# A change to a kernel

A Trainium2 kernel in Tile for eight cores. Each change is traced through the code before it is run; then its result is given, and at the end why.

## The inputs

From the reference program:

~~~python
D_MODEL = 1024
BATCH = 1
SEQ = 512
DEPTH = 1
RET_HEADS = 8
RET_DK = 64
RET_DV = 128
DN_HEADS = 8
DN_DK = 128
DN_DV = 128
CHUNK = 128
SHORT_CONV = 4
FFN_CONV = 3
D_FF = 2816
ROPE_BASE = 10000.0
EPS = 1e-6
GN_EPS = 1e-5
RET_QK = RET_HEADS * RET_DK
RET_V = RET_HEADS * RET_DV
DN_QK = DN_HEADS * DN_DK
DN_V = DN_HEADS * DN_DV
SPLITS = (RET_QK, RET_QK, RET_V, RET_V, DN_QK, DN_QK, DN_V, DN_V, DN_HEADS, DN_HEADS, D_MODEL, D_MODEL)
D_IN = sum(SPLITS)
DN_CONV_CH = 2 * DN_QK + DN_V
kernel_name = "retention_gated_deltanet_convffn_hybrid"
_drawn_inputs = setup_float32
def setup_float32(seed: int = 0) -> dict:
    key = jax.random.key(0)
    ks = jax.random.split(key, 20)
    f32 = jnp.float32
    nrm = lambda k, shape, s: jax.random.normal(k, shape, f32) * s
    dt = jnp.exp(jax.random.uniform(ks[6], (DEPTH, DN_HEADS), f32, np.log(1e-3), np.log(1e-1)))
    return {
        "x": jax.random.normal(ks[0], (BATCH, SEQ, D_MODEL), f32),
        "g_mix": 1.0 + nrm(ks[1], (DEPTH, D_MODEL), 0.05),
        "w_in": nrm(ks[2], (DEPTH, D_MODEL, D_IN), D_MODEL ** -0.5),
        "ret_norm_g": 1.0 + nrm(ks[3], (DEPTH, RET_V), 0.05),
        "dn_conv_w": nrm(ks[4], (DEPTH, SHORT_CONV, DN_CONV_CH), SHORT_CONV ** -0.5),
        "dn_a_log": jnp.log(jax.random.uniform(ks[5], (DEPTH, DN_HEADS), f32, 1.0, 16.0)),
        "dn_dt_bias": dt + jnp.log(-jnp.expm1(-dt)),
        "dn_norm_g": 1.0 + nrm(ks[7], (DEPTH, DN_DV), 0.05),
        "w_ret_br": nrm(ks[8], (DEPTH, RET_V, D_MODEL), RET_V ** -0.5),
        "w_dn_br": nrm(ks[9], (DEPTH, DN_V, D_MODEL), DN_V ** -0.5),
        "w_o": nrm(ks[10], (DEPTH, D_MODEL, D_MODEL), D_MODEL ** -0.5),
        "g_ffn": 1.0 + nrm(ks[11], (DEPTH, D_MODEL), 0.05),
        "w_up": nrm(ks[12], (DEPTH, D_MODEL, 2 * D_FF), D_MODEL ** -0.5),
        "ffn_conv_w": nrm(ks[13], (DEPTH, FFN_CONV, 2 * D_FF), FFN_CONV ** -0.5),
        "ffn_conv_b": nrm(ks[14], (DEPTH, 2 * D_FF), 0.01),
        "w_down": nrm(ks[15], (DEPTH, D_FF, D_MODEL), D_FF ** -0.5),
        "g_final": 1.0 + nrm(ks[16], (D_MODEL,), 0.05),
    }
def setup_float32(seed=0):
    import zlib
    import numpy as np
    out = dict(_drawn_inputs(seed))
    spreads = {}
    factors = {'ret_norm_g': 3.634, 'dn_norm_g': 3.374, 'ffn_conv_b': 8.0}
    for name, (base, spread) in spreads.items():
        noise = np.random.default_rng([zlib.crc32(name.encode()), seed]).standard_normal(out[name].shape)
        drawn = base * np.exp(spread * noise) if base else spread * noise
        out[name] = __import__('jax').numpy.asarray(drawn.astype(out[name].dtype))
    for name, factor in factors.items():
        out[name] = (out[name] * factor).astype(out[name].dtype)
    return out
def setup_inputs():
    return {k: jnp.asarray(v).astype(jnp.bfloat16) for k, v in setup_float32(0).items()}
~~~

## The kernel

This version passes the check below. Parts that the changes do not touch are left out, as marked.

~~~python
import numpy as np
import ml_dtypes
import concourse.bass as bass
from concourse import mybir
BF = mybir.dt.bfloat16
F32 = mybir.dt.float32
ACTF = mybir.ActivationFunctionType
ALU = mybir.AluOpType
NPB = ml_dtypes.bfloat16
T = 512
D = 1024
C = 128
NCH = 4
EPS = 1e-6
GN_EPS = 1e-5
FF = 2816
FFC = FF // 8
FTILES = [(0, 128), (128, 128), (256, 96)]
GROUPS = [list(range(8))]
def input_shard_spec():
    return {"w_down": (None, ("core_a", "core_b", "hbm"), None)}
def _consts():
    i = np.arange(128)
    ident = np.eye(128)
    sel = np.zeros((128, 4, 64))
    j = np.arange(64)
    for half in range(2):
        sel[64 * half + j, 2 * half, j] = 1.0
        sel[64 * half + j, 2 * half + 1, (j + 32) % 64] = 1.0
    sel = sel.reshape(128, 256)
    tri = (i[None, :] >= i[:, None]).astype(np.float64)
    tri_after = (i[None, :] < i[:, None]).astype(np.float64)
    up_incl = np.where(i[None, :] >= i[:, None], 0.0, -1e30)
    up_strict = np.where(i[None, :] > i[:, None], 0.0, -1e30)
    lo_strict_pos = -up_strict.T
    def blk(s):
        return i // s
    bd = (blk(16)[:, None] == blk(16)[None, :]).astype(np.float64)
    offs = []
    for s in (16, 32, 64):
        same = blk(2 * s)[:, None] == blk(2 * s)[None, :]
        offs.append((same & (blk(s)[:, None] < blk(s)[None, :])).astype(np.float64))
    cb = np.concatenate([ident, np.ones((128, 128)), tri, tri_after, up_incl, up_strict, lo_strict_pos, bd, *offs, sel], axis=1)
    return cb.astype(np.float32).astype(NPB)
def _head_tables():
    i = np.arange(128, dtype=np.float64)
    t = np.arange(T, dtype=np.float64)
    inv = 10000.0 ** (-np.arange(0, 64, 2, dtype=np.float64) / 64)
    ang = t[None, :] * inv[:, None]
    cos = np.concatenate([np.cos(ang), np.cos(ang)], axis=0)
    sin = np.concatenate([np.sin(ang), -np.sin(ang)], axis=0)
    tabs = []
    for h in range(8):
        lg = np.log(1.0 - 2.0 ** (-5.0 - h))
        xi = np.exp(lg * (t % 128 + 1.0))[None, :]
        c2 = np.concatenate([cos * xi, cos * 64.0 ** -0.5], axis=0)
        s2 = np.concatenate([sin * xi, sin * 64.0 ** -0.5], axis=0)
        dm = np.where(i[None, :] >= i[:, None], np.exp(-lg * (i[:, None] + 1.0)), 0.0)
        zeta = np.exp(lg * (127.0 - i))[:, None]
        cd = np.full((128, 1), np.exp(lg * 128))
        tabs.append(np.concatenate([c2, s2, dm, zeta, cd], axis=1))
    return np.stack(tabs).reshape(8 * 128, -1).astype(np.float32)
HT_W = 512 * 2 + 128 + 2
def kernel(tc, ins, outs):
    nc = tc.nc
    V, S, P, PE, SY = nc.vector, nc.scalar, nc.gpsimd, nc.tensor, nc.sync
    pid = SY.partition_id()
    pid_g = P.partition_id()
    x = ins["x"][0]
    w_in = ins["w_in"][0]
    cb_d = nc.inline_tensor(_consts(), name="cbt")
    ht_d = nc.inline_tensor(_head_tables(), name="htt")
    out = outs[0][0]
    with tc.sbuf_pool(name="sb", bufs=1) as sb, tc.psum_pool(name="ps", bufs=5) as psp, tc.psum_pool(name="psf", bufs=3) as psf, tc.manual_schedule(engines={mybir.EngineType.PE, mybir.EngineType.Activation}):
        def ps(name, shape=(128, 512), dt=F32):
            return psp.tile(list(shape), dt, name=name, tag="ps")
        def pf_(name, shape=(128, 512), dt=F32):
            return psf.tile(list(shape), dt, name=name, tag="psf")
        def t_(name, shape, dt=BF, tag=None):
            return sb.tile(list(shape), dt, name=name, tag=tag or name)
        xs = t_("xs", [128, 4, D])
        wt = {}
        for n in ("dk", "dq", "dv", "rqk", "rv", "rg", "dz", "gr", "gd"):
            wt[n] = t_("w_" + n, [128, 8, 128])
        wba = t_("wba", [128, 8, 2])
        cb = t_("cb", [128, 13 * 128])
# ... lines 87 to 98 left out
        def win(off, width):
            return w_in[:, bass.ds(pid * width + off, width)].rearrange("(k p) c -> p k c", p=128)
        xr = x.rearrange("(t p) d -> p t d", p=128)
        S.preload_act_table_set("natural_log_exp_and_others")
        S.dma_start(out=rowG[:], in_=ins["g_mix"][0].rearrange("(k p) -> k p", p=128))
        S.dma_start(out=cb[:, 0:256], in_=cb_d[:, 0:256])
        for t in range(4):
            SY.dma_start(out=xs[:, t, :], in_=xr[:, t, :])
        P.dma_start(out=rowC[:], in_=ins["dn_conv_w"][0].rearrange("k (j h c) -> k j h c", j=3, h=8)[:, :, bass.ds(pid_g, 1), :])
        P.dma_start(out=sc2[:, 0:1], in_=ins["dn_a_log"][0:1, bass.ds(pid_g, 1)].broadcast_to([128, 1]))
        P.dma_start(out=sc2[:, 1:2], in_=ins["dn_dt_bias"][0:1, bass.ds(pid_g, 1)].broadcast_to([128, 1]))
        SY.dma_start(out=cb[:, 256:], in_=cb_d[:, 256:])
        SY.dma_start(out=wba[:, :, 0:1], in_=w_in[:, bass.ds(pid + 7176, 1)].rearrange("(k p) c -> p k c", p=128))
        SY.dma_start(out=wba[:, :, 1:2], in_=w_in[:, bass.ds(pid + 7168, 1)].rearrange("(k p) c -> p k c", p=128))
        SY.dma_start(out=wt["dk"][:], in_=win(4096, 128))
        SY.dma_start(out=wt["dq"][:], in_=win(3072, 128))
        SY.dma_start(out=wt["dv"][:], in_=win(5120, 128))
        P.dma_start(out=rowB[0:1, :], in_=ins["ret_norm_g"][0:1, bass.ds(pid_g * 128, 128)])
        P.dma_start(out=rowB[1:2, :], in_=ins["dn_norm_g"][0:1, :])
        P.dma_start(out=rowB[2:10, :], in_=ins["g_ffn"][0].rearrange("(k p) -> k p", p=128))
        P.dma_start(out=rowB[10:18, :], in_=ins["g_final"].rearrange("(k p) -> k p", p=128))
# ... lines 120 to 131 left out
        for hf in range(2):
# ... lines 133 to 139 left out
        ident, onesb, tri, tri_after, mUi, mUs, mLs, mBD, mO0, mO1, mO2, _s0, _s1 = (cb[:, 128 * n:128 * n + 128] for n in range(13))
# ... lines 141 to 143 left out
        for e in (EPS, EPS * 128.0, GN_EPS):
            epst[e] = t_(f"eps{len(epst)}", [128, 1], F32)
            V.memset(epst[e][:], e)
        def rsq(dst, src, tmp, scale, eps):
            S.activation(tmp, src, ACTF.Ln, scale=scale, bias=epst[eps][0:tmp.shape[0]])
            S.activation(dst, tmp, ACTF.Exp, scale=-0.5)
        def load_lnexp():
            S.preload_act_table_set("natural_log_exp_and_others")
        def load_silu():
            S.preload_act_table_set("silu_and_others")
        def b4(m):
            return m.unsqueeze(1).broadcast_to([128, 4, 128])
        def c4(tl):
            return tl.rearrange("p (c i) -> p c i", c=4)
# ... lines 158 to 162 left out
        r_d = t_("r_d", [128, 8, 64])
        def a2a(cc, dst, src, k):
            inc = cc.remote_dma_broadcast_einops(dst, src, remote_sem=cc.sems[k], rearrange="R p S f -> S p R f")
            cc.wait_inc(cc.sems[k], inc, acquire=[dst])
        with tc.collective(replica_groups=GROUPS, shared_outs=[r_g[0][:], r_g[1][:], r_r[:], r_d[:]], sems=4) as cc:
            uT = t_("uT", [128, 8, T])
# ... lines 169 to 175 left out
            def warm(n):
                p = pf_("warm")
                for _ in range(n):
                    PE.matmul(p[:], wz[:, 0:128], wz[:], start=True, stop=True)
            warm(9)
            def sumsq(t):
                jk = sb.tile([128, D], BF, name="jk", tag=f"jk{t % 2}")
                if t % 2 == 0:
                    S.activation(jk[:], xs[:, t, :], ACTF.Square, accum_out=ss[t][:])
                else:
                    V.scalar_tensor_tensor(jk[:], xs[:, t, :], 1.0, xs[:, t, :], ALU.mult, ALU.mult, accum_out=ss[t][:])
            def xnorm(t):
                rsq(rs[t][:], ss[t][:], rs[t][:], 1.0 / D, EPS)
                V.tensor_scalar(xn[:, t, :], xs[:, t, :], rs[t][:], None, ALU.mult)
# ... lines 190 to 200 left out
            for h in range(2):
# ... lines 202 to 208 left out
                for pt, k0, k1, act_ in pts:
                    for k in range(k0, k1):
# ... lines 211 to 213 left out
                        else:
                            V.tensor_scalar(dst, pt[:, k - k0, :], parG[:, k:k + 1], None, ALU.mult)
            def projT(w, name, pool=ps):
                p = pool(name)
                for k in range(8):
                    PE.matmul(p[:], w(k), uT[:, k, :], start=(k == 0), stop=(k == 7))
                return p
            pzz = pf_("pzz", [128, 2, 4])
            def zz(c):
                for k in range(8):
                    PE.matmul(pzz[:, :, c], uT[:, k, c * 128:(c + 1) * 128], wba[:, k, :], start=(k == 0), stop=(k == 7))
# ... lines 225 to 235 left out
            xp = {}
            def conv_in(n, p, copy):
                xp[n] = t_("xp_" + n, [128, 3 + T])
                P.memset(xp[n][:, 0:3], 0.0)
                copy(xp[n][:, 3:], p[:])
# ... lines 241 to 262 left out
            V.tensor_copy(hl[:, 0], gl[:])
            V.tensor_tensor(hl[:, 1], gl[:], hl[:, 0], ALU.subtract)
            V.tensor_scalar(nhl[:], hl[:], -1.0, None, ALU.mult)
            y = {}
            def cs(c):
                return slice(c * 128, (c + 1) * 128)
            def g_conv(n, pool=ps):
                pcv = pool("pcv")
                for k in range(4):
                    PE.matmul(pcv[:], dgs[n, k][:], xp[n][:, k:k + T], start=(k == 0), stop=(k == 3))
                    yield .263
                y[n] = t_("y_" + n, [128, T])
                if n != "dv":
                    S.activation(y[n][:], pcv[:], ACTF.Silu)
                else:
                    xp["pcv"] = pcv
            def run(g):
                for _ in g:
                    pass
            conv_in("dq", p_dq, V.tensor_copy)
            load_silu()
            run(g_conv("dk"))
            run(g_conv("dq"))
            load_lnexp()
            def rowc(p, s, w, c, rhs, **kw):
                PE.matmul(p[:, cs(c)], hl[:, s, w, c:c + 1].broadcast_to([128, 128]), rhs, **kw)
            pc = pf_("pc", [128, 5, 4])
            for s in range(2):
                PE.matmul(pc[:, 4, :], tri, nhl[:, s, 0, :], start=(s == 0), stop=(s == 1))
            for s in range(2):
                PE.matmul(pc[:, 0, :], tri_after, hl[:, s, 0, :], start=(s == 0), stop=(s == 1))
            for s in range(2):
                PE.matmul(pc[:, 1, :], tri, hl[:, s, 0, :], start=(s == 0), stop=False)
                PE.matmul(pc[:, 1, :], ident, hl[:, s, 1, :], start=False, stop=(s == 1))
            for s in range(2):
                PE.matmul(pc[:, 2, :], ident, hl[:, s, 1, :], start=(s == 0), stop=(s == 1))
            for s in range(2):
                PE.matmul(pc[:, 3, :], onesb, hl[:, s, 0, :], start=(s == 0), stop=(s == 1))
            pcs = t_("pcs", [128, 5, 4], F32)
            V.tensor_copy(pcs[:], pc[:])
            def decay(p, dst, mask):
                for c in range(4):
                    V.scalar_tensor_tensor(dst[:, cs(c)], p[:, cs(c)], pcs[:, 4, c:c + 1], mask, ALU.add, ALU.add)
                S.activation(dst[:], dst[:], ACTF.Exp)
            pGb = pf_("pGb")
            for c in range(4):
                for s in range(2):
                    rowc(pGb, s, 1, c, ident, start=(s == 0), stop=False)
                    rowc(pGb, s, 0, c, tri, start=False, stop=(s == 1))
            ones_q = t_("ones_q", [128, 128])
            P.memset(ones_q[:], 128.0)
            def l2_sum(n, ones):
                sq = t_("sq_" + n, [128, T], tag="sq" + n)
                V.tensor_tensor(sq[:], y[n][:], y[n][:], ALU.mult)
                p = ps("pl2")
                PE.matmul(p[:], ones, sq[:], start=True, stop=True)
                return p
            def l2_fin(n, p, eps):
                e = t_("e_" + n, [128, T], F32, tag={"dk": "jk1", "dq": "jk0"}[n])
                r = t_("r_" + n, [128, T])
                rsq(r[:], p[:], e[:], 1.0, eps)
                V.tensor_tensor(y[n][:], y[n][:], r[:], ALU.mult)
                return y[n]
            pk = l2_sum("dk", onesb)
            pq = l2_sum("dq", ones_q[:])
            p_dv = projT(lambda k: wt["dv"][:, k, :], "pj")
            kT = l2_fin("dk", pk, EPS)
            LTb = t_("LTb", [128, T], F32)
            decay(pGb, LTb, mUs)
            qT = l2_fin("dq", pq, EPS * 128.0)
            cols = t_("cols", [128, 4, 4], F32)
            S.activation(cols[:], pcs[:, 0:4, :], ACTF.Exp)
            conv_in("dv", p_dv, S.copy)
            def tp4(src, pool=ps):
                p = pool("ptp", [128, 4, 128], BF)
                for c in range(4):
                    PE.transpose(p[:, c, :], src[:, c * 128:(c + 1) * 128], ident)
                return p
            def bc(col):
                return col.unsqueeze(2).broadcast_to([128, 4, 128])
            R = {}
            parB = t_("parB", [128, 18], F32)
            def g_mm(p, w):
                for k in range(8):
                    PE.matmul(p[:], wt[w][:, k, :], uT[:, k, :], start=(k == 0), stop=(k == 7))
                    yield .263
            def f_par():
                pp = pf_("ppB", [128, 18], BF)
                PE.transpose(pp[:], rowB[:], ident[0:18, 0:18])
                V.tensor_copy(parB[:], pp[:])
                yield .1
            def f_rqk():
                p = pf_("prq")
                yield from g_mm(p, "rqk")
                R["tc"] = t_("tc", [128, T])
                R["ts"] = t_("ts", [128, T])
                V.tensor_tensor(R["tc"][:], p[:], ht[:, 0:512], ALU.mult)
                V.tensor_tensor(R["ts"][:], p[:], ht[:, 512:1024], ALU.mult)
            def f_rot(n, h, eng):
                p = pf_("prot", [64, T])
                PE.matmul(p[:], sel[:, 2 * h, :], R["tc"][:], start=True, stop=False)
                yield .263
                PE.matmul(p[:], sel[:, 2 * h + 1, :], R["ts"][:], start=False, stop=True)
                yield .263
                R[n] = t_(n, [64, T])
                eng(R[n][:], p[:])
            def f_decay():
                p = pf_("pG")
                for c in range(4):
                    for s in range(2):
                        rowc(p, s, 0, c, tri, start=(s == 0), stop=(s == 1))
                    yield .13
                R["eG"] = t_("eG", [128, T], F32)
                S.activation(R["eG"][:], p[:], ACTF.Exp)
                R["LT"] = t_("LT", [128, T], F32)
                decay(p, R["LT"], mUi)
            def f_rv():
                p = pf_("prv", [128, 4, 128])
                for t in range(4):
                    for k in range(8):
                        PE.matmul(p[:, t, :], uT[:, k, t * 128:(t + 1) * 128], wt["rv"][:, k, :], start=(k == 0), stop=(k == 7))
                        yield .066
                mu = t_("mu", [128, 4], F32)
                V.reduce_sum(mu[:], p[:], axis=mybir.AxisListType.X)
                V.tensor_scalar(mu[:], mu[:], 1.0 / 128, None, ALU.mult)
                R["rv"] = t_("rv", [128, 4, 128])
                V.tensor_tensor(R["rv"][:], p[:], bc(mu[:]), ALU.subtract)
            def f_kz():
                p = pf_("pkz", [128, 4, 64], BF)
                for c in range(4):
                    PE.transpose(p[:, c, :], R["rk"][:, cs(c)], ident[0:64, 0:64])
                    yield .06
                R["kz"] = t_("kz", [128, 4, 64])
                S.activation(R["kz"][:], p[:], ACTF.Copy, scale=ht[:, 1152:1153])
            def f_sc():
                p = pf_("psc")
                for c in range(4):
                    PE.matmul(p[:, cs(c)], R["rk"][:, cs(c)], R["rq"][:, cs(c)], start=True, stop=True)
                    yield .066
                R["sc"] = t_("sc", [128, T])
                V.tensor_tensor(c4(R["sc"][:]), c4(p[:]), b4(ht[:, 1024:1152]), ALU.mult)
            def f_st():
                p = pf_("pSr", [64, 3, 128])
                Sr = [None]
                for c in range(3):
                    PE.matmul(p[:, c, :], R["kz"][:, c, :], R["rv"][:, c, :], start=True, stop=True)
                    yield .066
                for c in range(3):
                    s = t_(f"Sr{c}", [64, 128])
                    if c == 0:
                        V.tensor_copy(s[:], p[:, 0, :])
                    else:
                        V.scalar_tensor_tensor(s[:], Sr[c][:], ht[0:64, 1153:1154], p[:, c, :], ALU.mult, ALU.add)
                    Sr.append(s)
                R["Sr"] = Sr
            def f_pr():
                p = pf_("pr")
                for c in range(4):
                    PE.matmul(p[:, cs(c)], R["rv"][:, c, :], R["sc"][:, cs(c)], start=True, stop=(c == 0))
                    if c:
                        PE.matmul(p[:, cs(c)], R["Sr"][c][:], R["rq"][:, cs(c)], start=False, stop=True)
                    yield .13
                R["pr"] = p
            def f_gate(n, g):
                p = pf_("pz")
                yield from g_mm(p, n)
                R[n] = t_("zs_" + n, [128, T])
                S.activation(R[n][:], p[:], ACTF.Silu)
            def finish(p, zg, g, eps, dst, name, pool):
                sq = t_("fsq_" + name, [128, T], tag={"r": "sqdk", "d": "sqdq"}[name])
                S.activation(sq[:], p[:], ACTF.Square)
                pn = pool("pn")
                PE.matmul(pn[:], onesb, sq[:], start=True, stop=True)
                yield .263
                r = t_("fr_" + name, [128, T], F32, tag={"r": "w_dk", "d": "w_dq"}[name])
                m = t_("fm_" + name, [128, T])
                V.scalar_tensor_tensor(m[:], p[:], parB[:, g:g + 1], zg[:], ALU.mult, ALU.mult)
                rsq(r[:], pn[:], r[:], 1.0 / 128, eps)
                V.tensor_tensor(dst, m[:], r[:], ALU.mult)
            def f_ret():
                yield from finish(R["pr"], R["rg"], 0, GN_EPS, s_r[:].rearrange("p s i -> p (s i)"), "r", pf_)
                a2a(cc, r_r[:], s_r[:], 1)
            def f_gr():
                p = pf_("pgr")
                yield from g_mm(p, "gr")
                S.activation(s_g[0][:], p[:].rearrange("p (s i) -> p s i", s=8), ACTF.Tanh, scale=0.5)
                a2a(cc, r_g[0][:], s_g[0][:], 0)
            def f_gd():
                p = pf_("pgd")
                yield from g_mm(p, "gd")
                V.tensor_copy(s_g[1][:], p[:].rearrange("p (s i) -> p s i", s=8))
                a2a(cc, r_g[1][:], s_g[1][:], 3)
            def f_do(f):
                f()
                yield 0.0
            def f_dvs():
                S.activation(y["dv"][:], xp["pcv"][:], ACTF.Silu)
                yield 0.0
            fills = [f_par(), f_rqk(), f_rv(), f_rot("rq", 0, S.copy), f_rot("rk", 1, S.copy), f_decay(), f_kz(), g_conv("dv", pf_), f_sc(), f_do(load_silu), f_dvs(), f_st(), f_gate("dz", 1), f_gate("rg", 0), f_pr(), f_gr(),
                     f_do(load_lnexp), f_ret(), f_gd()]
            debt = [0.0]
            def F(budget):
                debt[0] += budget
                while fills and debt[0] > 0:
                    try:
                        debt[0] -= next(fills[0])
                    except StopIteration:
                        fills.pop(0)
            pg = ps("pg")
            for c in range(4):
                PE.matmul(pg[:, cs(c)], kT[:, cs(c)], kT[:, cs(c)], start=True, stop=True)
            AT = t_("AT", [128, T])
            Ad = t_("Ad", [128, T])
            AdT = t_("AdT", [128, T])
            V.tensor_tensor(AT[:], pg[:], LTb[:], ALU.mult)
            V.tensor_tensor(c4(AdT[:]), c4(AT[:]), b4(mBD), ALU.mult)
            F(1.0)
            pad = tp4(AdT)
            S.copy(c4(Ad[:]), pad[:])
            X1 = t_("X1", [128, T])
            V.tensor_tensor(c4(X1[:]), b4(ident), c4(AdT[:]), ALU.subtract)
            AO = []
            for l in range(3):
                a = t_(f"AO{l}", [128, T])
                P.tensor_tensor(c4(a[:]), c4(AT[:]), b4(mOff[l]), ALU.mult)
                AO.append(a)
            F(0.8)
            evn = [0]
            def ev(dst, p):
                evn[0] += 1
                if evn[0] % 2:
                    V.tensor_copy(dst, p)
                else:
                    S.copy(dst, p)
            def mm4(l, r):
                p = ps("ms")
                for c in range(4):
                    PE.matmul(p[:, cs(c)], l[:, cs(c)], r[:, cs(c)], start=True, stop=True)
                return p
            pairs = {}
            def out_tile(name):
                key = name[1:].rstrip("T") if name[0] != "A" else name.rstrip("T")
                tag = {"A2": "w_dk", "A4": "w_dq", "2": "w_dv", "4": "jk0", "8": "jk1"}.get(key)
                if tag:
                    if key not in pairs:
                        pairs[key] = t_("pair" + key, [128, 2, T], tag=tag)
                    return pairs[key][:, int(name[0] == "X" or name[-1] == "T"), :]
                return t_(name, [128, T])[:]
            def mmc(name, l, r, add=None, eng=None):
                p = mm4(l, r)
                o = out_tile(name)
                if add is None:
                    (eng or S.copy)(o, p[:])
                else:
                    V.tensor_tensor(o, p[:], add, ALU.add)
                return o
            T1 = t_("T1", [128, T])
            V.tensor_tensor(c4(T1[:]), b4(ident), c4(Ad[:]), ALU.subtract)
            X1, T1 = X1[:], T1[:]
            A2 = mmc("A2", AdT, Ad)
            A2T = mmc("A2T", Ad, AdT, eng=V.tensor_copy)
            F(1.2)
            A4 = mmc("A4", A2T, A2)
            X2 = mmc("X2", A2, X1, X1)
            A4T = mmc("A4T", A2, A2T)
            T2 = mmc("T2", X1, A2, T1)
            F(1.2)
            kn = tp4(kT)
            vk = t_("vk", [128, 4, 256])
            kdec = t_("kdec", [128, 4, 128])
            X4 = mmc("X4", A4, X2, X2)
            A8 = mmc("A8", A4T, A4)
            T4 = mmc("T4", X2, A4, T2)
            F(1.2)
            V.tensor_tensor(vk[:, :, 128:256], kn[:], bc(cols[:, 1, :]), ALU.mult)
            V.tensor_tensor(kdec[:], kn[:], bc(cols[:, 0, :]), ALU.mult)
            Tm = mmc("T8", X4, A8, T4)
            Xm = mmc("X8", A8, X4, X4)
            F(1.2)
            for l in range(3):
                p = mm4(AO[l], Tm)
                W = t_(f"W{l}", [128, T], tag=("xp_dk", "xp_dq", "W2")[l])
                V.tensor_tensor(c4(W[:]), b4(ident), c4(p[:]), ALU.subtract)
                F(1.2)
                if l < 2:
                    Tm2 = mmc(f"Tm{l}", Xm, W)
                    Xn = mmc(f"Xm{l}", W, Xm, eng=V.tensor_copy if l < 2 else None)
                    Tm = Tm2
                else:
                    Xn = mmc(f"Xm{l}", W, Xm, eng=V.tensor_copy if l < 2 else None)
                if l == 1:
                    pa = ps("pa")
                    for c in range(4):
                        PE.matmul(pa[:, cs(c)], kT[:, cs(c)], qT[:, cs(c)], start=True, stop=True)
                    at = t_("at", [128, T])
                    V.tensor_tensor(at[:], pa[:], R["LT"][:], ALU.mult)
                    qd = t_("qd", [128, T])
                    V.tensor_tensor(qd[:], qT[:], R["eG"][:], ALU.mult)
                    vn = tp4(y["dv"])
                    V.tensor_tensor(vk[:, :, 0:128], vn[:], bc(cols[:, 2, :]), ALU.mult)
                F(1.2)
                Xm = Xn
            uw = t_("uw", [128, 4, 256])
            for c2 in range(2):
                p = ps("puw", [128, 2, 256])
                for cc_ in range(2):
                    c = 2 * c2 + cc_
                    PE.matmul(p[:, cc_, :], Xm[:, cs(c)], vk[:, c, :], start=True, stop=True)
                (S.copy, V.tensor_copy)[c2](uw[:, 2 * c2:2 * c2 + 2, :], p[:])
            F(0.5)
            pM = ps("pM")
            pQ = ps("pQ")
            for c in range(1, 3):
                PE.matmul(pM[:, cs(c)], uw[:, c, 128:256], kdec[:, c, :], start=True, stop=True)
            for c in range(1, 4):
                PE.matmul(pQ[:, cs(c)], uw[:, c, 128:256], at[:, cs(c)], start=True, stop=True)
            QW = t_("QW", [128, T])
            MT = t_("MT", [128, 3, 128])
            for c in range(1, 3):
                V.scalar_tensor_tensor(MT[:, c, :], ident, cols[:, 3, c:c + 1], pM[:, cs(c)], ALU.mult, ALU.subtract)
            F(0.3)
            St = [None]
            for c in range(3):
                p = ps("pS", [128, 128])
                PE.matmul(p[:], kdec[:, c, :], uw[:, c, 0:128], start=True, stop=(c == 0))
                if c:
                    PE.matmul(p[:], MT[:, c, :], St[c][:], start=False, stop=True)
                s = t_(f"St{c}", [128, 128])
                S.copy(s[:], p[:])
                St.append(s)
                if c == 0:
                    V.tensor_tensor(QW[:, 128:], qd[:, 128:], pQ[:, 128:], ALU.subtract)
            po = ps("po")
            for c in range(4):
                PE.matmul(po[:, cs(c)], uw[:, c, 0:128], at[:, cs(c)], start=True, stop=(c == 0))
                if c:
                    PE.matmul(po[:, cs(c)], St[c][:], QW[:, cs(c)], start=False, stop=True)
            fin = finish(po, R["dz"], 1, EPS, s_d[:].rearrange("p s i -> p (s i)"), "d", ps)
            F(0.6)
            run(fin)
            a2a(cc, r_d[:], s_d[:], 2)
            F(100.0)
        r_u = t_("r_u", [128, 2, 8, 4, 64], tag="xs")
        r_y = [t_(f"r_y{n}", [128, 8, w, 64], tag=g) for n, (w, g) in enumerate(((4, "xn"), (2, "w_rv"), (2, "w_rg")))]
        s_y = [t_(f"s_y{n}", [128, 8, w, 64], tag=g) for n, (w, g) in enumerate(((4, "uT"), (2, "w_dz"), (2, "w_gr")))]
        s_o = [t_(f"s_o{h}", [64, 512], tag=("vk", "W2")[h]) for h in range(2)]
        r_oa = t_("r_oa", [64, 8, 512], tag="w_ret")
        r_ob = t_("r_ob", [64, 8, 512], tag="w_dn")
        def tokmm(name, w, rhs):
            p = ps(name, [128, 8, 64])
            for d in range(8):
                for k in range(8):
                    PE.matmul(p[:, d, :], w[:, k, d * 128:(d + 1) * 128], rhs[:, k, :], start=(k == 0), stop=(k == 7))
            return p
        m1 = t_("m1", [128, 8, 64], tag="tc")
        m2 = t_("m2", [128, 8, 64], tag="ts")
        thd = t_("thd", [128, 8, 64], F32, tag="LT")
        yr = tokmm("yr", w_ret, r_r)
        V.scalar_tensor_tensor(m1[:], r_g[0][:], 1.0, yr[:], ALU.add, ALU.mult)
        load_silu()
        S.activation(thd[:], r_g[1][:], ACTF.Tanh, scale=0.5)
        load_lnexp()
        with tc.collective(replica_groups=GROUPS, shared_outs=[r_u[:], r_y[0][:], r_y[1][:], r_y[2][:], r_oa[:], r_ob[:]], sems=7) as cc:
            pf = pf_("pf", [128, 3, 8], BF)
            for i, (o, n) in enumerate(FTILES):
                PE.transpose(pf[0:n, i, :], frows[:, o:o + n], ident[0:8, 0:8])
            fpar = t_("fpar", [128, 3, 8], F32)
            V.tensor_copy(fpar[:, 0:2, :], pf[:, 0:2, :])
# ... lines 631 to 642 left out
            ph = [(ps, pf_)[h]("ph", [128, 4, 64]) for h in range(2)]
            def wo(src, k0, first, last):
                for d in range(8):
                    for k in range(k0, k0 + 4):
                        PE.matmul(ph[d // 4][:, d % 4, :], w_o[:, k, d * 128:(d + 1) * 128], src[:, k, :], start=(first and d % 4 == 0 and k == k0), stop=(last and d % 4 == 3 and k == k0 + 3))
# ... lines 648 to 655 left out
            for h in range(2):
                V.scalar_tensor_tensor(hT[:, 4 * h:4 * h + 4], ph[h][:], 0.5, xoT[:, 4 * h:4 * h + 4], ALU.mult, ALU.add)
            def rstd64(src, name, parts):
                sq = t_("q_" + name, [128, 8, 64], tag="sqdq")
                pn = ps("pn64", [128, 64])
                for d0, d1 in parts:
                    S.activation(sq[:, d0:d1], src[:, d0:d1], ACTF.Square)
                    for k in range(d0, d1):
                        PE.matmul(pn[:], onesb, sq[:, k, :], start=(k == 0), stop=(k == 7))
                r = t_("rr_" + name, [128, 64], F32)
                rsq(r[:], pn[:], r[:], 1.0 / D, EPS)
                return r[:].unsqueeze(1).broadcast_to([128, 8, 64])
# ... lines 668 to 673 left out
            for hf in range(2):
                dst = r_u[:, hf].rearrange("p r k i -> p r (k i)")
                inc = cc.remote_dma_broadcast_einops(dst, s_u[:, 4 * hf:4 * hf + 4].rearrange("p k i -> p (k i)"), remote_sem=cc.sems[hf], repeat="R p f -> S p R f")
                cc.wait_inc(cc.sems[hf], inc, acquire=[dst])
            load_silu()
            act = t_("act", [128, 3, T])
# ... lines 680 to 683 left out
            def upmm(i, hf, k0, k1):
                o, n = FTILES[i]
                for k in range(k0, k1):
                    PE.matmul(ups[i, hf][0:n].rearrange("p (r i) -> p r i", r=8), w_up[:, k, hf * FFC + o:hf * FFC + o + n], r_u[:, k // 4, :, k % 4, :], start=(k == 0), stop=(k == 7))
            cva = {i: t_(f"a0_{i}", [128, 2, T], F32, tag=("tmpA2", "ht")[i]) for i in range(2)}
            def tap(i, hf):
                n = FTILES[i][1]
                a0, p = cva[i][:, hf, :], ups[i, hf]
                S.activation(a0[0:n], p[0:n], ACTF.Identity, scale=fpar[0:n, i, 3 * hf + 2:3 * hf + 3], bias=fpar[0:n, i, 6 + hf:7 + hf])
                V.scalar_tensor_tensor(a0[0:n, 1:], p[0:n, 0:T - 1], fpar[0:n, i, 3 * hf + 1:3 * hf + 2], a0[0:n, 1:], ALU.mult, ALU.add)
                V.scalar_tensor_tensor(a0[0:n, 2:], p[0:n, 0:T - 2], fpar[0:n, i, 3 * hf:3 * hf + 1], a0[0:n, 2:], ALU.mult, ALU.add)
            def glu(i):
                n = FTILES[i][1]
                sg = t_(f"sg{i}", [128, T], tag=("A", "AT")[i])
                S.activation(sg[0:n], cva[i][0:n, 0, :], ACTF.Silu)
                V.tensor_tensor(act[0:n, i, :], cva[i][0:n, 1, :], sg[0:n], ALU.mult)
# ... lines 700 to 716 left out
            upmm(2, 1, 0, 8)
            S.copy(upp[1][:, 2:], ups[2, 1][0:96])
            pcf = []
            def cmm(hf):
                pcf.append((ps, pf_)[hf]("pcf"))
                for k in range(3):
                    PE.matmul(pcf[hf][0:96], dgf[3 * hf + k][:], upp[hf][:, k:k + T], start=(k == 0), stop=(k == 2))
            pds = {}
            def down(d, i, first, last):
                n = FTILES[i][1]
                if first:
                    pds[d] = (ps, pf_)[d % 2]("pdn")
                PE.matmul(pds[d][:], w_dw[0:n, i, d * 128:(d + 1) * 128], act[0:n, i, :], start=first, stop=last)
            EX = [(0, 4), (4, 6), (6, 8)]
            cmm(0)
            for d in range(3):
                down(d, 0, True, False)
            cmm(1)
            sg2 = t_("sg2", [128, T], tag="at")
            S.activation(sg2[0:96], pcf[0][0:96], ACTF.Silu, bias=fpar[0:96, 2, 6:7])
            V.scalar_tensor_tensor(act[0:96, 2, :], pcf[1][0:96], fpar[0:96, 2, 7:8], sg2[0:96], ALU.add, ALU.mult)
            for d in range(3):
                down(d, 1, False, False)
            down(3, 0, True, False)
            down(3, 1, False, False)
            for x_, (d0, d1) in enumerate(EX):
                for d in range(d0, d1):
                    if d >= 4:
                        down(d, 0, True, False)
                        down(d, 1, False, False)
                    down(d, 2, False, True)
                    (V.tensor_copy, S.copy)[d % 2](s_y[x_][:, :, d - d0, :], pds[d][:].rearrange("p (s i) -> p s i", s=8))
                a2a(cc, r_y[x_][:].rearrange("p r d i -> p r (d i)"), s_y[x_][:].rearrange("p r d i -> p r (d i)"), 2 + x_)
            load_lnexp()
            yo = t_("yo", [128, 8, 64], F32, tag="LT")
            for x_, (d0, d1) in enumerate(EX):
                p = ps("psum", [128, d1 - d0, 64])
                for r in range(8):
                    PE.matmul(p[:], ident, r_y[x_][:, r], start=(r == 0), stop=(r == 7))
                V.tensor_tensor(yo[:, d0:d1, :], p[:], hT[:, d0:d1, :], ALU.add)
            yg = t_("yg", [128, 8, 64], F32, tag="tmpC")
            P.tensor_tensor(yg[:], yo[:], parB[:, 10:18].unsqueeze(2).broadcast_to([128, 8, 64]), ALU.mult)
            r3 = rstd64(yo, "y", EX)
            ob = t_("ob", [128, 8, 64], tag="rk")
            V.tensor_tensor(ob[:], yg[:], r3, ALU.mult)
            for hf in range(2):
                pot = ps("pot", [64, 4, 128], BF)
                for k in range(4):
                    PE.transpose(pot[:, k, :], ob[:, 4 * hf + k, :], ident)
                (V.tensor_copy, S.copy)[hf](s_o[hf][:], pot[:].rearrange("p k c -> p (k c)"))
                r_o = (r_oa, r_ob)[hf]
                inc = cc.remote_dma_broadcast_einops(r_o[:], s_o[hf][:], remote_sem=cc.sems[5 + hf], repeat="R p f -> S p R f")
                cc.wait_inc(cc.sems[5 + hf], inc, acquire=[r_o[:]])
        for hf in range(2):
            SY.dma_start(out=out.rearrange("(r p) c -> p r c", p=64)[:, :, 512 * hf:512 * hf + 512], in_=(r_oa, r_ob)[hf][:])
~~~

## The check

Each version is built for the chip and then run in the instruction-level simulator with its race detector on. The run must end, and the outputs must be finite and agree with the reference within bounds. A version can fail by a data race, a semaphore race, a deadlock, NaN or inf, wrong values, a read of memory that it has not written, or a refusal by the build. The simulator fills memory that was never written with NaN and refuses most reads of bytes that still belong to an earlier tile. Tile gives a tile its slot at its first write; tiles of one tag take their slots in the order in which the code first writes them, while other ready work may be reordered; a deadlock over slots is found when the kernel is built. The race detector takes semaphore waits and drains, with what follows from them, as order. Queue order serves between TensorE's matmuls and transposes, except in the row-tile case below; on another engine it does not order a compute instruction's write after an earlier compute instruction's read, whatever the distance. It also counts as data races, when nothing orders them, two engines on one PSUM bank and 32-partition quadrant, reads included; two matmuls from different row tiles of one tiling mode into one bank and quadrant; and two Pool instructions in which different Q7 cores both read or both write the same 16 partitions, the cores being counted from each operand's start partition. A wait on an engine's compute instruction covers its earlier compute instructions. Most reads of SBUF or PSUM bytes last written under another tensor's name are refused, padding included.

## Change 1, to the kernel above

~~~diff
--- before.py
+++ after.py
@@ -71,7 +71,7 @@
     cb_d = nc.inline_tensor(_consts(), name="cbt")
     ht_d = nc.inline_tensor(_head_tables(), name="htt")
     out = outs[0][0]
-    with tc.sbuf_pool(name="sb", bufs=1) as sb, tc.psum_pool(name="ps", bufs=5) as psp, tc.psum_pool(name="psf", bufs=3) as psf, tc.manual_schedule(engines={mybir.EngineType.PE, mybir.EngineType.Activation}):
+    with tc.sbuf_pool(name="sb", bufs=1) as sb, tc.psum_pool(name="ps", bufs=4) as psp, tc.psum_pool(name="psf", bufs=4) as psf, tc.manual_schedule(engines={mybir.EngineType.PE, mybir.EngineType.Activation}):
         def ps(name, shape=(128, 512), dt=F32):
             return psp.tile(list(shape), dt, name=name, tag="ps")
         def pf_(name, shape=(128, 512), dt=F32):
@@ -300,10 +300,9 @@
                 PE.matmul(pc[:, 3, :], onesb, hl[:, s, 0, :], start=(s == 0), stop=(s == 1))
             pcs = t_("pcs", [128, 5, 4], F32)
             V.tensor_copy(pcs[:], pc[:])
-            def decay(p, dst, mask):
+            def decay_sum(p, dst, mask):
                 for c in range(4):
                     V.scalar_tensor_tensor(dst[:, cs(c)], p[:, cs(c)], pcs[:, 4, c:c + 1], mask, ALU.add, ALU.add)
-                S.activation(dst[:], dst[:], ACTF.Exp)
             pGb = pf_("pGb")
             for c in range(4):
                 for s in range(2):
@@ -328,7 +327,8 @@
             p_dv = projT(lambda k: wt["dv"][:, k, :], "pj")
             kT = l2_fin("dk", pk, EPS)
             LTb = t_("LTb", [128, T], F32)
-            decay(pGb, LTb, mUs)
+            decay_sum(pGb, LTb, mUs)
+            S.activation(LTb[:], LTb[:], ACTF.Exp)
             qT = l2_fin("dq", pq, EPS * 128.0)
             cols = t_("cols", [128, 4, 4], F32)
             S.activation(cols[:], pcs[:, 0:4, :], ACTF.Exp)
@@ -351,6 +351,11 @@
                 PE.transpose(pp[:], rowB[:], ident[0:18, 0:18])
                 V.tensor_copy(parB[:], pp[:])
                 yield .1
+            wsum = t_("wsum", [128, 8], F32)
+            V.reduce_sum(wsum[:], wt["rv"][:], axis=mybir.AxisListType.X)
+            P.tensor_scalar(wsum[:], wsum[:], -1.0 / 128, None, ALU.mult)
+            wrc = t_("wrc", [128, 8, 128], tag="w_rv")
+            P.tensor_tensor(wrc[:], wt["rv"][:], wsum[:].unsqueeze(2).broadcast_to([128, 8, 128]), ALU.add)
             def f_rqk():
                 p = pf_("prq")
                 yield from g_mm(p, "rqk")
@@ -375,18 +380,17 @@
                 R["eG"] = t_("eG", [128, T], F32)
                 S.activation(R["eG"][:], p[:], ACTF.Exp)
                 R["LT"] = t_("LT", [128, T], F32)
-                decay(p, R["LT"], mUi)
+                decay_sum(p, R["LT"], mUi)
+            def lt_exp():
+                S.activation(R["LT"][:], R["LT"][:], ACTF.Exp)
             def f_rv():
                 p = pf_("prv", [128, 4, 128])
                 for t in range(4):
                     for k in range(8):
-                        PE.matmul(p[:, t, :], uT[:, k, t * 128:(t + 1) * 128], wt["rv"][:, k, :], start=(k == 0), stop=(k == 7))
+                        PE.matmul(p[:, t, :], uT[:, k, t * 128:(t + 1) * 128], wrc[:, k, :], start=(k == 0), stop=(k == 7))
                         yield .066
-                mu = t_("mu", [128, 4], F32)
-                V.reduce_sum(mu[:], p[:], axis=mybir.AxisListType.X)
-                V.tensor_scalar(mu[:], mu[:], 1.0 / 128, None, ALU.mult)
                 R["rv"] = t_("rv", [128, 4, 128])
-                V.tensor_tensor(R["rv"][:], p[:], bc(mu[:]), ALU.subtract)
+                S.copy(R["rv"][:], p[:])
             def f_kz():
                 p = pf_("pkz", [128, 4, 64], BF)
                 for c in range(4):
@@ -458,8 +462,8 @@
             def f_dvs():
                 S.activation(y["dv"][:], xp["pcv"][:], ACTF.Silu)
                 yield 0.0
-            fills = [f_par(), f_rqk(), f_rv(), f_rot("rq", 0, S.copy), f_rot("rk", 1, S.copy), f_decay(), f_kz(), g_conv("dv", pf_), f_sc(), f_do(load_silu), f_dvs(), f_st(), f_gate("dz", 1), f_gate("rg", 0), f_pr(), f_gr(),
-                     f_do(load_lnexp), f_ret(), f_gd()]
+            fills = [f_par(), f_rqk(), f_rv(), f_rot("rq", 0, S.copy), f_rot("rk", 1, S.copy), g_conv("dv", pf_), f_kz(), f_sc(), f_decay(), f_st(), f_do(lt_exp), f_do(load_silu), f_dvs(),
+                     f_gate("dz", 1), f_gr(), f_gate("rg", 0), f_pr(), f_do(load_lnexp), f_ret(), f_gd()]
             debt = [0.0]
             def F(budget):
                 debt[0] += budget
@@ -494,10 +498,12 @@
                     V.tensor_copy(dst, p)
                 else:
                     S.copy(dst, p)
-            def mm4(l, r):
+            def mm4(l, r, plus=None):
                 p = ps("ms")
                 for c in range(4):
-                    PE.matmul(p[:, cs(c)], l[:, cs(c)], r[:, cs(c)], start=True, stop=True)
+                    PE.matmul(p[:, cs(c)], l[:, cs(c)], r[:, cs(c)], start=True, stop=plus is None)
+                    if plus is not None:
+                        PE.matmul(p[:, cs(c)], ident, plus[:, cs(c)], start=False, stop=True)
                 return p
             pairs = {}
             def out_tile(name):
@@ -508,8 +514,8 @@
                         pairs[key] = t_("pair" + key, [128, 2, T], tag=tag)
                     return pairs[key][:, int(name[0] == "X" or name[-1] == "T"), :]
                 return t_(name, [128, T])[:]
-            def mmc(name, l, r, add=None, eng=None):
-                p = mm4(l, r)
+            def mmc(name, l, r, add=None, eng=None, plus=None):
+                p = mm4(l, r, plus)
                 o = out_tile(name)
                 if add is None:
                     (eng or S.copy)(o, p[:])
@@ -521,29 +527,29 @@
             X1, T1 = X1[:], T1[:]
             A2 = mmc("A2", AdT, Ad)
             A2T = mmc("A2T", Ad, AdT, eng=V.tensor_copy)
-            F(1.2)
+            F(1.3)
             A4 = mmc("A4", A2T, A2)
             X2 = mmc("X2", A2, X1, X1)
             A4T = mmc("A4T", A2, A2T)
             T2 = mmc("T2", X1, A2, T1)
-            F(1.2)
+            F(1.3)
             kn = tp4(kT)
             vk = t_("vk", [128, 4, 256])
             kdec = t_("kdec", [128, 4, 128])
             X4 = mmc("X4", A4, X2, X2)
             A8 = mmc("A8", A4T, A4)
             T4 = mmc("T4", X2, A4, T2)
-            F(1.2)
+            F(1.3)
             V.tensor_tensor(vk[:, :, 128:256], kn[:], bc(cols[:, 1, :]), ALU.mult)
             V.tensor_tensor(kdec[:], kn[:], bc(cols[:, 0, :]), ALU.mult)
             Tm = mmc("T8", X4, A8, T4)
-            Xm = mmc("X8", A8, X4, X4)
-            F(1.2)
+            Xm = mmc("X8", A8, X4, plus=X4)
+            F(1.3)
             for l in range(3):
                 p = mm4(AO[l], Tm)
                 W = t_(f"W{l}", [128, T], tag=("xp_dk", "xp_dq", "W2")[l])
                 V.tensor_tensor(c4(W[:]), b4(ident), c4(p[:]), ALU.subtract)
-                F(1.2)
+                F(1.3)
                 if l < 2:
                     Tm2 = mmc(f"Tm{l}", Xm, W)
                     Xn = mmc(f"Xm{l}", W, Xm, eng=V.tensor_copy if l < 2 else None)
@@ -560,7 +566,7 @@
                     V.tensor_tensor(qd[:], qT[:], R["eG"][:], ALU.mult)
                     vn = tp4(y["dv"])
                     V.tensor_tensor(vk[:, :, 0:128], vn[:], bc(cols[:, 2, :]), ALU.mult)
-                F(1.2)
+                F(1.3)
                 Xm = Xn
             uw = t_("uw", [128, 4, 256])
             for c2 in range(2):
@@ -570,28 +576,33 @@
                     PE.matmul(p[:, cc_, :], Xm[:, cs(c)], vk[:, c, :], start=True, stop=True)
                 (S.copy, V.tensor_copy)[c2](uw[:, 2 * c2:2 * c2 + 2, :], p[:])
             F(0.5)
-            pM = ps("pM")
-            pQ = ps("pQ")
-            for c in range(1, 3):
-                PE.matmul(pM[:, cs(c)], uw[:, c, 128:256], kdec[:, c, :], start=True, stop=True)
-            for c in range(1, 4):
-                PE.matmul(pQ[:, cs(c)], uw[:, c, 128:256], at[:, cs(c)], start=True, stop=True)
-            QW = t_("QW", [128, T])
-            MT = t_("MT", [128, 3, 128])
-            for c in range(1, 3):
-                V.scalar_tensor_tensor(MT[:, c, :], ident, cols[:, 3, c:c + 1], pM[:, cs(c)], ALU.mult, ALU.subtract)
-            F(0.3)
+            pS = [ps("pS", [128, 128]) for c in range(2)]
             St = [None]
-            for c in range(3):
-                p = ps("pS", [128, 128])
+            def state(c):
+                p = pS[c] if c < 2 else ps("pS", [128, 128])
                 PE.matmul(p[:], kdec[:, c, :], uw[:, c, 0:128], start=True, stop=(c == 0))
                 if c:
                     PE.matmul(p[:], MT[:, c, :], St[c][:], start=False, stop=True)
                 s = t_(f"St{c}", [128, 128])
-                S.copy(s[:], p[:])
+                V.tensor_copy(s[:], p[:])
                 St.append(s)
-                if c == 0:
-                    V.tensor_tensor(QW[:, 128:], qd[:, 128:], pQ[:, 128:], ALU.subtract)
+            QW = t_("QW", [128, T])
+            MT = t_("MT", [128, 3, 128])
+            state(0)
+            pM = ps("pM")
+            pQ = pf_("pQ")
+            for c in range(1, 3):
+                PE.matmul(pM[:, cs(c)], uw[:, c, 128:256], kdec[:, c, :], start=True, stop=True)
+            for c in range(1, 3):
+                V.scalar_tensor_tensor(MT[:, c, :], ident, cols[:, 3, c:c + 1], pM[:, cs(c)], ALU.mult, ALU.subtract)
+            for c in range(1, 4):
+                PE.matmul(pQ[:, cs(c)], uw[:, c, 128:256], at[:, cs(c)], start=True, stop=True)
+            F(0.3)
+            state(1)
+            V.tensor_tensor(QW[:, 128:], qd[:, 128:], pQ[:, 128:], ALU.subtract)
+            F(0.3)
+            state(2)
+            F(0.3)
             po = ps("po")
             for c in range(4):
                 PE.matmul(po[:, cs(c)], uw[:, c, 0:128], at[:, cs(c)], start=True, stop=(c == 0))
@@ -754,16 +765,25 @@
                 for r in range(8):
                     PE.matmul(p[:], ident, r_y[x_][:, r], start=(r == 0), stop=(r == 7))
                 V.tensor_tensor(yo[:, d0:d1, :], p[:], hT[:, d0:d1, :], ALU.add)
-            yg = t_("yg", [128, 8, 64], F32, tag="tmpC")
-            P.tensor_tensor(yg[:], yo[:], parB[:, 10:18].unsqueeze(2).broadcast_to([128, 8, 64]), ALU.mult)
-            r3 = rstd64(yo, "y", EX)
-            ob = t_("ob", [128, 8, 64], tag="rk")
-            V.tensor_tensor(ob[:], yg[:], r3, ALU.mult)
+            ygT = t_("ygT", [128, 8, 64], tag="rk")
+            sqy = t_("q_y", [128, 8, 64], tag="sqdq")
+            pny = pf_("pny", [64, 1])
+            pots = [ps("pot", [64, 4, 128], BF) for _ in range(2)]
+            for d0, d1 in EX:
+                V.tensor_tensor(ygT[:, d0:d1], yo[:, d0:d1], parB[:, 10 + d0:10 + d1].unsqueeze(2).broadcast_to([128, d1 - d0, 64]), ALU.mult)
+                S.activation(sqy[:, d0:d1], yo[:, d0:d1], ACTF.Square)
+                for k in range(d0, d1):
+                    PE.matmul(pny[:], sqy[:, k, :], onesb[:, 0:1], start=(k == 0), stop=(k == 7))
+                for k in range(d0, d1):
+                    PE.transpose(pots[k // 4][:, k % 4, :], ygT[:, k, :], ident)
+            ry = t_("ry", [64, 1], F32)
+            rsq(ry[:], pny[:], ry[:], 1.0 / D, EPS)
             for hf in range(2):
-                pot = ps("pot", [64, 4, 128], BF)
-                for k in range(4):
-                    PE.transpose(pot[:, k, :], ob[:, 4 * hf + k, :], ident)
-                (V.tensor_copy, S.copy)[hf](s_o[hf][:], pot[:].rearrange("p k c -> p (k c)"))
+                src = pots[hf][:].rearrange("p k c -> p (k c)")
+                if hf == 0:
+                    V.tensor_scalar(s_o[0][:], src, ry[:], None, ALU.mult)
+                else:
+                    S.activation(s_o[1][:], src, ACTF.Copy, scale=ry[:])
                 r_o = (r_oa, r_ob)[hf]
                 inc = cc.remote_dma_broadcast_einops(r_o[:], s_o[hf][:], remote_sem=cc.sems[5 + hf], repeat="R p f -> S p R f")
                 cc.wait_inc(cc.sems[5 + hf], inc, acquire=[r_o[:]])
~~~

### Trace

1. The diff, hunk by hunk.
 - Pools: `ps` goes from `bufs=5` to 4, `psf` from 3 to 4.
 - `decay` becomes `decay_sum`, with the Exp moved out; `LTb` gets its Exp at once, `R["LT"]` in a new `lt_exp`.
 - New `wsum` [128, 8] F32 and `wrc` [128, 8, 128] bf16 with `tag="w_rv"`, built by V and P from `wt["rv"]`.
 - `f_rv` multiplies by `wrc`; the mean over PSUM goes, and `S.copy` evacuates.
 - `fills` is reordered: `g_conv("dv")` earlier, `f_decay` later, `lt_exp` added, `f_gr` ahead of `rg`.
 - `mm4`/`mmc` gain `plus`, used for X8; the `F(1.2)` calls become `F(1.3)`.
 - State section: two `pS` tiles named early, `state(c)`, and `pQ` in `psf`.
 - Tail: `ygT` (tag "rk"), `sqy` (tag "sqdq"), `pny` [64, 1], two `pots`, `ry` [64, 1].

2. Pools. 4 + 4 is 8 tiles of one 2 KiB bank each, the 8 banks of PSUM. In the state section the first writes on `ps` are pS[0], pM, pS[1], then the third pS: four tiles. `po` is the next and takes a slot whose earlier tile (`puw`, `pS[0]`, `pM`) has readers that are already written above it. A `tile()` call takes no slot, so naming pS[1] before pM is harmless. On `psf`, `xp["pcv"]` holds one slot from `g_conv("dv")` to `f_dvs`, and three remain for `f_kz`, `f_sc`, `f_decay` and `f_st`, which run one after another. The `ups` allocations are left out, so the up-projection's slot count cannot be formed.

3. `decay_sum` and `lt_exp`. Does `at` read `R["LT"]` after its Exp was issued? Costs up to `f_do(lt_exp)`: .1 + 2.104 + 2.112 + .526 + .526 + 1.052 + .24 + .264 + .52 + .198 = 7.64. Budgets before `at` at l = 1: 1.0 + .8 + 4 × 1.3 + 2.6 (l = 0) + 1.3 = 10.9. So `lt_exp`, `load_silu` and `f_dvs` are all issued by then, and `tp4(y["dv"])` finds its data too. This closes on the sum.

4. Table sets. `lt_exp` stands before `f_do(load_silu)`, so its Exp meets the ln/exp set. `f_gr`'s Tanh stood between the two loads before and still does. `f_do(load_lnexp)` is reached at about 14.5. The budget at the last `F` before `run(fin)` is 10.9 + 1.3 + 2.6 + .5 + .9 + .6 = 16.8, so the Ln of `finish(po, ...)` follows the load.

5. The arithmetic of `wrc`. `V.reduce_sum(wsum[:], wt["rv"][:], axis=X)` gives [128, 8] sums over 128 columns. P scales by -1/128 and adds the result to each column. u·(W − mean of W's columns) equals u·W minus its mean over the head's 128 outputs, which is what `mu` removed. All the operands of P are in SBUF, so the Trainium skill's ban on PSUM for GPSIMD is not touched. The values are right if the instruction can run.

6. The slot of `wrc`. The first writes under tag `w_rv`, up to that of `wrc`, are these. `wt[n] = t_("w_" + n, [128, 8, 128])` with n = "rv" has name `w_rv`, and `t_` uses `tag or name`, so its tag is also `w_rv`. The pool is `sb` with `bufs=1`, hence one slot. Now `wrc = t_("wrc", [128, 8, 128], tag="w_rv")` asks for the same slot. Its first write is `P.tensor_tensor(wrc[:], wt["rv"][:], wsum..., ALU.add)`.
 Question: can the slot be free when that instruction is to be scheduled? The slot is freed by the release of `wt["rv"]`, and a release depends on every accessor of the tile. The accessors are the load, `V.reduce_sum`, and this same `P.tensor_tensor`, which reads `wt["rv"][:]`. The instruction needs the slot for `wrc`, the slot needs the release, and the release needs the instruction. That is a cycle of one instruction.

7. Is it perhaps an in-place update, as with `rsq(rs[t][:], ss[t][:], rs[t][:], ...)` or `P.tensor_scalar(wsum[:], wsum[:], ...)`? Those name one tile on both sides, so no second allocation occurs. Here `wrc` and `wt["rv"]` are two tile objects. Other tag reuse in the printed code, such as `r` in `finish` on "w_dk", `W` on "xp_dk" or `yo` on "LT", writes the new tile with an instruction that does not read the old tile of that tag. So no printed line depends on a handover within one instruction. The slot rule has no exception for equal shapes or elementwise access. A second slot does not exist under `bufs=1`. The cycle stands whatever the order of other work, and such a cycle is found at build.

8. The X8 change. `mm4` with `plus` runs, per c, a `start=True, stop=False` matmul and then `ident`ᵀ·X4 with `start=False`. Does the next c's start spoil the earlier sum? By the Trainium skill's PSUM page a start clears the bank's written bits, not its data. Each column group is complete before the next opens, so the data stays. X8 is then A8ᵀ·X4 + X4, as with the former add.

9. State section. `MT[:, c, :]` for c = 1, 2 is written before `state(1)` reads `MT[:, 1, :]`. `St[1]` exists after `state(0)`. `QW[:, 128:]` is written before `po` uses `QW[:, cs(c)]` for c ≥ 1. Nothing is read unwritten.

10. Tail. `pny` [64, 1] takes `sqy[:, k, :]` ([128, 64]) as stationary and `onesb[:, 0:1]` as moving, k = 0 starting and k = 7 stopping. The transposes between write other banks, so the accumulation survives. The factor `ry` per token on 64 partitions fits `pots` [64, 4, 128], and `rsq` slices its bias to 64 partitions through `tmp.shape[0]`. The (0, 4) trip fills pots[0]; (4, 6) and (6, 8) fill pots[1]. The tags "rk" and "sqdq" have old tiles whose readers stand far above and are not inputs of the new writers. Right.

11. Weighing. Steps 2 to 5 and 8 to 10 show no fault in what is printed; the unseen `ups` lines leave a small doubt. Step 6 is certain on every schedule and is met at build, before any simulation: the add that makes `wrc` waits for the slot that its own operand `wt["rv"]` holds. The forecast is a deadlock over the one `w_rv` slot.

Verdict before the run: it deadlocks (chance of passing: 9 in 100).

### Result

The version deadlocked.

~~~text
concourse.bass_interp.DeadlockException: Deadlock detected!
Tile wrc_491 (needed by I-492, InstTensorTensor from kernel.py::358) is waiting for a slot of tag 'w_rv' of pool 'sb' (bufs=1); all of that tag's slots are held by w_rv_114.
If the tiles on a line above must be live at the same time, raise bufs= for their tag or give some of them another tag.
Core 0, ins I-549, InstMatmult from kernel.py::390 deadlocked waiting for instruction I-492, InstTensorTensor from kernel.py::358 to complete in instruction I-549
Core 0, ins I-550, InstMatmult from kernel.py::390 deadlocked waiting for instruction I-492, InstTensorTensor from kernel.py::358 to complete in instruction I-550
Core 0, ins I-550, InstMatmult from kernel.py::390 deadlocked waiting for instruction I-549, InstMatmult from kernel.py::390 to start in instruction I-550
Core 0, ins I-551, InstMatmult from kernel.py::390 deadlocked waiting for instruction I-550, InstMatmult from kernel.py::390 to start in instruction I-551
Core 0, ins I-554, InstMatmult from kernel.py::390 deadlocked waiting for instruction I-492, InstTensorTensor from 
~~~

## Trying a fix

Step 6 found it: I-492 at line 358 is that add, wrc_491 the new tile, w_rv_114 the `wt["rv"]` it reads; the matmuls at line 390 only wait for I-492. Centring the weights in their own tile needs no second slot. No other printed line slips likewise.

~~~diff
--- before.py
+++ after.py
@@ -355,6 +355,6 @@
             V.reduce_sum(wsum[:], wt["rv"][:], axis=mybir.AxisListType.X)
             P.tensor_scalar(wsum[:], wsum[:], -1.0 / 128, None, ALU.mult)
-            wrc = t_("wrc", [128, 8, 128], tag="w_rv")
-            P.tensor_tensor(wrc[:], wt["rv"][:], wsum[:].unsqueeze(2).broadcast_to([128, 8, 128]), ALU.add)
+            wrc = wt["rv"]
+            P.tensor_tensor(wrc[:], wrc[:], wsum[:].unsqueeze(2).broadcast_to([128, 8, 128]), ALU.add)
             def f_rqk():
                 p = pf_("prq")
~~~

With one tile on both sides no slot changes hands. The add is elementwise on identical addresses, waits for the sums, and precedes the matmuls of `f_rv`; only they read the weights afterwards. No space is added. The remaining risk is a fault that the deadlock hid, most likely a slot count in the left-out `ups` lines or the early projections, now that `ps` has four slots. That leaves a moderate doubt. Chance of passing: 82 in 100.

The patched version passed the check.

The run passed, so the in-place add cures the deadlock for the check; it was not run on a chip. The whole change is kept; given up are the uncentred weights, which no printed line reads later. "The matmuls at line 390 only wait for I-492" is too narrow: I-550 also waits for I-549, and I-551 for I-550. The forecast's doubt about left-out lines was a guess. Giving `wrc` its own tag would be another way, at the price of a further tile in SBUF; it was not run.

## Why change 1 failed

Tiles of one tag share its `bufs` slots, and a tile gets its slot at its first write, which with `bufs=1` cannot come before the old tile's release. That release depends on every accessor, so an instruction that reads the old tile and first writes the new one waits for itself. The rule is Tile's slot allocation. Before the change `f_rv` read `wt["rv"]` directly and subtracted the mean after the product, so no second tile asked for the slot at this point.

On a chip. The build stops while the instructions are being ordered, so no program exists and nothing reaches a chip.

The trace in hindsight. The forecast was right. Step 6 decided it, and step 7 correctly set it apart from the in-place forms such as `P.tensor_scalar(wsum[:], wsum[:], ...)`. The recounted sums agree: 7.64 up to `lt_exp`, 10.9 before `at`, 16.8 at the last `F` before `run(fin)`. Step 2 left the `ups` slots open because their lines are left out. The patched version, with the same pools and the rest of the change in place, settles that doubt for the check. It passed with the fills order, `plus`, the state section and the tail together, but no run tested any of them alone.

To carry over. When a new tile is given the tag of an existing one in a pool with `bufs=1`, check whether the instruction that first writes it also reads the tile that holds the slot; if so it waits for its own completion, and using another slot avoids that, and so does writing the old tile in place where nothing needs its old values later.
